# A change to a kernel

A Trainium2 kernel in raw Bass. Each change is traced through the code before it is run; then its result is given, and at the end why.

## The inputs

From the reference program:

~~~python
D_MODEL = 1024
BATCH = 1
SEQ = 1024
DEPTH = 1
DEC_BATCH = 8
DEC_SEQ = 1
PAST_LEN = 2048
PAGE_SIZE = 128
MLA_HEADS = 8
MLA_Q_RANK = 256
MLA_KV_RANK = 128
MLA_NOPE_DIM = 64
MLA_ROPE_DIM = 32
MLA_V_DIM = 64
MLA_LATENT = MLA_KV_RANK + MLA_ROPE_DIM
DIL_PATTERNS = ((128, 1), (512, 4), (2048, 16))
DIL_GROUP_HEADS = 4
DIL_HEADS = DIL_GROUP_HEADS * len(DIL_PATTERNS)
DIL_HEAD_DIM = 64
D_FF = 2816
ROPE_THETA = 10000.0
RMS_EPS = 1e-6
Q_BLOCK = 128
N_BRANCHES = 2
IN_SPLITS = (MLA_Q_RANK, MLA_KV_RANK, MLA_ROPE_DIM,
             DIL_HEADS * DIL_HEAD_DIM, DIL_HEADS * DIL_HEAD_DIM, DIL_HEADS * DIL_HEAD_DIM,
             N_BRANCHES * D_MODEL)
IN_COLS = sum(IN_SPLITS)
kernel_name = "mla_dilated_gated_macaron_step"
~~~

The reference program's inputs, by name, type and shape:

~~~text
x_prompt: float32 [1, 1024, 1024]
x_sample: float32 [8, 1, 1024]
cache_mla: float32 [1, 160, 128, 160]
cache_win0: float32 [1, 8, 128, 2, 4, 64]
cache_win1: float32 [1, 8, 512, 2, 4, 64]
cache_win2: float32 [1, 8, 2048, 2, 4, 64]
page_table: int32 [8, 16]
norm_ffn1: float32 [1, 1024]
ffn1_w_gate: float32 [1, 1024, 2816]
ffn1_w_up: float32 [1, 1024, 2816]
ffn1_w_down: float32 [1, 2816, 1024]
norm_mix: float32 [1, 1024]
w_in: float32 [1, 1024, 4768]
b_gate: float32 [1, 2048]
mla_q_norm: float32 [1, 256]
mla_kv_norm: float32 [1, 128]
mla_w_uq: float32 [1, 256, 768]
mla_w_uk: float32 [1, 128, 8, 64]
mla_w_uv: float32 [1, 128, 8, 64]
w_o_mla: float32 [1, 512, 1024]
w_o_dil: float32 [1, 256, 1024]
w_out: float32 [1, 1024, 1024]
norm_ffn2: float32 [1, 1024]
ffn2_w_gate: float32 [1, 1024, 2816]
ffn2_w_up: float32 [1, 1024, 2816]
ffn2_w_down: float32 [1, 2816, 1024]
norm_final: float32 [1024]
~~~

## The kernel

This version passes the check below. Parts that the changes do not touch are left out, as marked.

~~~python
from contextlib import ExitStack
import numpy as np
import concourse.bass as bass
from concourse import mybir
F32 = mybir.dt.float32
F32R = mybir.dt.float32r
BF16 = mybir.dt.bfloat16
U16 = mybir.dt.uint16
I32 = mybir.dt.int32
ALU = mybir.AluOpType
ACT = mybir.ActivationFunctionType
AX = mybir.AxisListType.X
P = 128
# ... lines 14 to 16 left out
NS = 8
# ... lines 18 to 27 left out
NG = 3
GH = 4
HD = 64
# ... lines 31 to 35 left out
MSCALE = float(96 ** -0.5)
DSCALE = float(HD ** -0.5)
# ... lines 38 to 42 left out
U_MIX = U_GATE + 16
U_OUT = U_MIX + KD
U_FFN2 = U_OUT + KD
N_UNIT = U_FFN2 + U_FFN
RING = 4
RAW = 2
UW = 1024
PW = 768
G_NORM = [0, 8, 16, 24]
G_Q, G_KV, G_BIAS = 32, 34, 35
N_GAIN = 51
N_DDS = NS + 2
N_DDX = N_DDS + 5
# ... lines 56 to 61 stand in the diff
    def by(self, instruction):
        instruction.then_inc(self.sem, 1)
        self.k += 1
        return self.base + self.k
    def loop(self, i, per):
        self.before = self.base + self.k
        self.base, self.k, self.per = i * per + self.before, 0, per
    def end(self, n):
        assert self.k == self.per, (self.k, self.per)
        self.base, self.k = self.before + n * self.per, 0
def build(nc, io):
    with ExitStack() as ctx:
        def sem(name):
            return ctx.enter_context(nc.semaphore(name))
# ... lines 76 to 89 left out
        st_max = sb("st_max", [P, 8])
# ... lines 91 to 101 left out
        def at(offset, name, shape, dt=F32):
            n = 4
            for s in shape[1:]:
                n *= s
            assert offset % 32 == 0 and offset + n <= ARENA, (name, offset, n)
            return nc.alloc_sbuf_tensor_at(name, shape, dt, offset=base + offset)
# ... lines 108 to 157 left out
        wukT = at(74496, "wukT", [64, MH * P])
        wuv = at(78592, "wuv", [P, MH * 64])
        qabs = at(80640, "qabs", [P, NS, MH])
        q_rope = at(80896, "q_rope", [32, NS, MH])
        s_tmp = at(81152, "s_tmp", [NS * MH, NS])
        s_stat = at(81184, "s_stat", [NS * MH, 8])
        s_new = at(81216, "s_new", [NS * MH, NS])
        s_newT = at(81248, "s_newT", [NS, NS * MH])
        ckv_nat = at(81504, "ckv_nat", [NS, P])
        olat = at(82016, "olat", [P, NS, MH])
        dprobs = at(24576, "dprobs", [NS * MH, PAST])
        dprobsT = at(32768, "dprobsT", [P, NPG, NS * MH])
        olatT = at(36864, "olatT", [MH, NS * P])
# ... lines 171 to 189 stand in the diff
        comb = at(26112, "comb", [P, 2, 8, 256])
        od_hi = at(66048, "od_hi", [P, 2, TOK], F32R)
        od_lo = at(74304, "od_lo", [P, 2, TOK], F32R)
        m_hi = at(0, "m_hi", [P, KD, TOK], F32R)
        m_lo = at(33024, "m_lo", [P, KD, TOK], F32R)
        sgt = at(115616, "sgt", [P, 2, 2, TW])
        gated = at(121248, "gated", [P, TW])
        ps = ctx.enter_context(nc.psum_tensor("ps", [P, 8, 512], F32))
        x_landed = [sem(f"x_landed{t}") for t in range(NT)]
        norm_const_landed = sem("norm_const_landed")
        const_landed = sem("const_landed")
        N_CONST = 8
        cleared = sem("cleared")
# ... lines 203 to 284 left out
        qd_landed = sem("qd_landed")
        dd_pe = sem("dd_pe")
        dd_v = sem("dd_v")
        dd_act = sem("dd_act")
        dd_pool = sem("dd_pool")
        g_landed = [sem(f"g_landed{s}") for s in range(2)]
        gs_ready = sem("gs_ready")
        gmax_done = sem("gmax_done")
        gneg_done = sem("gneg_done")
        gp_done = sem("gp_done")
        gT_ready = sem("gT_ready")
        gT_even = sem("gT_even")
# ... lines 297 to 303 stand in the diff
        oa_ready = sem("oa_ready")
        od_hi_done = sem("od_hi_done")
        od_done = sem("od_done")
        sg_landed = [sem(f"sg_landed{s}") for s in range(2)]
        y_ready = sem("y_ready")
        g_mulA = sem("g_mulA")
        g_mulB = sem("g_mulB")
        merged = sem("merged")
        m_hi_done = sem("m_hi_done")
        m_ready = sem("m_ready")
        out_ready = sem("out_ready")
        out_evac = sem("out_evac")
# ... lines 316 to 343 left out
        def group_tile(g, n):
            s, per = STRIDE[g], SEQ // P // STRIDE[g]
            first = n // per + (n % per) * P * s
            return slice(first, first + (P - 1) * s + 1, s)
# ... lines 348 to 353 left out
        def n_dve_read(c, t):
            return 3 * (c - 4) + t + 1
        N_VST = [sum(2 if j % 9 == 8 else 1 for j in range(s, 9 * NG, 2)) for s in range(2)]
        def n_rope_add(e):
            return 4 * (e // 3) + e % 3 + 1 + (e % 3 == 2)
        STEPS = [(h, i) for h in range(2) for i in range(8)]
        PT_GROUPS = []
        for s, (h, i) in enumerate(STEPS):
            for a in range(0, i + 1, 4):
                PT_GROUPS.append((s, a, min(4, i + 1 - a)))
        GROUP_OF = [[n for n, gr in enumerate(PT_GROUPS) if gr[0] == s] for s in range(16)]
        assert len(PT_GROUPS) == 24
# ... lines 366 to 372 stand in the diff
        block = ctx.enter_context(nc.Block())
        @block.sync
        def _(sp):
            def load_unit(n, s):
                sp.dma_start(raw[:, s], io["wstream"][bass.ds(n, 1)].rearrange("a p c -> p (a c)")
                             ).then_inc(w_landed[s], 16)
            def shift_window(g, first, n):
                src = win_in[g][:, bass.ds(first + 1, n)].rearrange("b w k h e -> b w (k h e)")
                dst = win_out[g][:, bass.ds(first, n)].rearrange("b w k h e -> b w (k h e)")
                sp.dma_start(dst, src).then_inc(win_copied, 16)
            def load_x(t):
                sp.dma_start(x[:, :, tile(t)], io["xT"].rearrange("m p t -> p m t")[:, :, tile(t)]
                             ).then_inc(x_landed[t], 16)
            load_x(0)
            sp.dma_start(ones[:], io["ones"]).then_inc(norm_const_landed, 16)
            sp.dma_start(gains[:], io["gains"]).then_inc(norm_const_landed, 16)
# ... lines 389 to 392 left out
            for dst, src in ((ident, "ident"), (identb.bitcast(U16), "identb"), (masks.bitcast(U16), "masks"),
                             (rope_m, "rope_m"), (rope_c, "rope_c"), (rope_s, "rope_s"), (seq_mask, "seq_mask"),
                             (pages, "pages")):
                sp.dma_start(dst[:], io[src]).then_inc(const_landed, 16)
# ... lines 397 to 403 left out
            for n in range(4 * N2 + RAW, U_MIX):
                sp.wait_ge(split_done, n - RAW + 1)
                load_unit(n, n % RAW)
                if n == 4 * N2 + RAW + 1:
                    sp.wait_ge(down_evac, 2 + 24 * NPAIR)
                    sp.dma_start(io["x_mid"], x[:].rearrange("p m t -> p (m t)")).then_inc(x_kept, 16)
            sp.wait_ge(proj_ready, 96)
            sp.dma_start(pw_raw[:], io["pairw"][0]).then_inc(pw_landed, 16)
# ... lines 412 to 415 left out
            for p in range(4):
                with sp.Fori(0, 2 * NPG) as j:
                    page = sp.value_load(pages[0:1, bass.ds(j + 2 * NPG * p, 1)], min_val=0,
                                         max_val=io["cache_mla"].shape[1] - 1)
                    sp.dma_start(latn[:, bass.ds(j + 2 * NPG * p, 1), :],
                                 io["cache_mla"][0, bass.ds(page, 1)].rearrange("a p c -> p a c")
                                 ).then_inc(latn_landed[p], 16)
                if p < 3:
                    sp.wait_ge(pw_split, p + 1)
                    sp.dma_start(pw_raw[:], io["pairw"][p + 1]).then_inc(pw_landed, 16)
            sp.wait_ge(om_done, 9)
            sp.dma_start(wukT[:], io["wukT"]).then_inc(dec_landed, 16)
            sp.dma_start(wuv[:], io["wuv"]).then_inc(dec_landed, 16)
            def load_group(g):
                sp.dma_start(q_g[g % 2][:], io["q_T"][g].rearrange("c p t -> p c t")).then_inc(g_landed[g % 2], 16)
                sp.dma_start(k_g[g % 2][:], io["k_T"][g].rearrange("c p t -> p c t")).then_inc(g_landed[g % 2], 16)
                sp.dma_start(v_g[g % 2][:], io["v_sub"][g].rearrange("(n p) c -> p n c", p=P)
# ... lines 433 to 436 left out
                sp.wait_ge(v_stored[s], 16 * N_VST[s])
            load_group(0)
            sp.wait_ge(snat_stored, 16 * 10)
            sp.wait_ge(latn_read, NS)
            for b in range(NS):
                sp.dma_start(q_b[:, b], io["q_nat"][b:b + 1].to_broadcast([P, NG * 256])).then_inc(kvd_landed[b], 16)
                for g, (w, d) in enumerate(GROUPS):
                    sp.dma_start(kv_d[:, g, b], win_in[g][b].rearrange("(i d) k h e -> d i (k h e)", d=d)[0]
                                 ).then_inc(kvd_landed[b], 16)
                if b == 1:
                    sp.wait_ge(om_done, 11)
                    for k, name in enumerate(("q_rows", "k_rows", "v_rows")):
# ... lines 449 to 467 stand in the diff
            sp.wait_ge(od_done, 5)
            for m in range(KD):
                for t in range(NT):
                    j = NT * m + t
                    if j >= 2:
                        sp.wait_ge(g_mulB, j - 1)
                    sp.dma_start(sgt[:, j % 2, :, 0:TILES[t][1]],
                                 io["gates"].rearrange("(a m) p t -> m p a t", a=2)[m][:, :, tile(t)]
                                 ).then_inc(sg_landed[j % 2], 16)
                if m == 1:
                    sp.wait_ge(od_done, 5)
                    sp.dma_start(x[:].rearrange("p m t -> p (m t)"), io["x_mid"]).then_inc(x_back, 16)
# ... lines 480 to 482 left out
            first = U_MIX + RAW + KD
            with sp.Fori(0, N1) as i:
                for k in range(4):
                    sp.wait_ge(split_done, 4 * i + (first + k - RAW + 1))
                    load_unit(4 * i + (first + k), (first + k) % RAW)
                shift_window(1, i * ROWS1, ROWS1)
            shift_window(0, 0, GROUPS[0][0] - 1)
            first += 4 * N1
            n_loop = (N_UNIT - first) // 4
            with sp.Fori(0, n_loop) as i:
                for k in range(4):
                    sp.wait_ge(split_done, 4 * i + (first + k - RAW + 1))
                    load_unit(4 * i + (first + k), (first + k) % RAW)
            for n in range(first + 4 * n_loop, N_UNIT):
                sp.wait_ge(split_done, n - RAW + 1)
                load_unit(n, n % RAW)
            for t in range(NT):
                sp.wait_ge(xn_done, 3 * 24 + KD * (t + 1))
                sp.dma_start(io["yT"].rearrange("m p t -> p m t")[:, :, tile(t)], x[:, :, tile(t)]
# ... lines 502 to 506 left out
        def _(pool):
# ... lines 508 to 527 left out
            def split_units(first, end):
                with pool.Fori(first // RING, end // RING) as i:
                    for k in range(RING):
                        split_unit(RING * i + k, k, 32 * i + 16 * (k // RAW + 1), RING * i + k - RING + 1)
            def split_straight(first, end):
                for n in range(first, end):
# ... lines 534 to 568 left out
            for b in range(NS):
                pool.wait_ge(kvd_landed[b], 64)
                if b >= 2:
                    pool.wait_ge(dd_v, b - 1)
                nc.gpsimd.tensor_tensor(qk_d[:, b % 2], kv_d[:, :, b, 0:256],
                                        q_b[:, b].rearrange("p (g c) -> p g c", g=NG), ALU.mult).then_inc(dd_pool, 1)
# ... lines 575 to 580 left out
        def _(pe):
            mm = nc.tensor.matmul
            def mm3(out, wh, wl, xh, xl, start, stop):
                a = mm(out, wh, xh, start=start, stop=False)
                mm(out, wh, xl, start=False, stop=False)
                return a, mm(out, wl, xh, start=False, stop=stop)
            def norm(q, t):
# ... lines 588 to 590 left out
                mm(ps[:, t, 0:TILES[t][1]], ones[:], acc[:, tile(t)], start=True, stop=True).then_inc(ss_ready, 1)
# ... lines 592 to 631 left out
            def ffn(w, n0, released):
# ... lines 633 to 635 left out
                with pe.Fori(0, (NPAIR - 1) // 2) as i:
                    for half in range(2):
                        s = 2 * half
                        n = 12 * i + (n0 + 4 + 6 * half)
                        gate_up(4 * i + (f0 + 2 + 2 * half), 0, n, s, 2)
                        gate_up(4 * i + (f0 + 3 + 2 * half), 1, n + 2, (s + 2) % 4, 2)
                        down(2 * i + (p0 + half), half, n + 4, s)
# ... lines 643 to 674 left out
            for g in range(NG):
# ... lines 676 to 678 left out
                for i in range(9):
# ... lines 680 to 682 left out
                    cols = group_tile(g, i) if i < 8 else slice(TOK - P, TOK)
                    out = ps[:, 6 + j % 2, 0:256]
                    for k in range(KD):
# ... lines 686 to 688 left out
                        a = mm(out, u_hi[:, k, cols], wh, start=k == 0, stop=False)
                        mm(out, u_lo[:, k, cols], wh, start=False, stop=False)
                        b = mm(out, u_hi[:, k, cols], wl, start=False, stop=k == KD - 1)
# ... lines 692 to 694 left out
                if g == 1:
                    pe.wait_ge(small_sq, 3)
                    pe.wait_ge(dve_read, n_dve_read(15, 2))
                    for t in range(NT):
                        mm(ps[:, t, 0:TILES[t][1]], ones[:], stage[:, 0, tile(t)], start=True, stop=False)
                        mm(ps[:, t, 0:TILES[t][1]], ones[:], stage[:, 1, tile(t)], start=False, stop=True
                           ).then_inc(small_ss, 1)
                    for t in range(NT):
                        mm(ps[:, 3 + t, 0:TILES[t][1]], ones[:], stage[:, 2, tile(t)], start=True, stop=True
# ... lines 704 to 723 left out
            with pe.Fori(0, 4) as i:
# ... lines 725 to 738 left out
                for c in range(2):
                    half = slice(512 * c, 512 * c + 512)
                    _, last = mm3(ps[:, 6 + c, :], pw_hi[:, 512:640], pw_lo[:, 512:640],
                                  ckv_hi[:, half], ckv_lo[:, half], True, True)
# ... lines 743 to 745 left out
                for n in range(8):
                    out = ps[:, n // 4, (n % 4) * P:(n % 4 + 1) * P]
                    cols = slice(n * P, n * P + P)
                    mm(out, ckv_hi[:, cols], pw_hi[:, 640:768], start=True, stop=False)
                    mm(out, ckv_lo[:, cols], pw_hi[:, 640:768], start=False, stop=False)
                    last = mm(out, ckv_hi[:, cols], pw_lo[:, 640:768], start=False, stop=True)
# ... lines 752 to 755 left out
                def scores(s):
# ... lines 757 to 759 left out
                    for a in range(0, n + 1, 4):
# ... lines 761 to 763 left out
                        last = mm(ps[:, bank, 0:w], qT[h][0:96, n * P:(n + 1) * P],
                                  kT[h][0:96, a * P:a * P + w], start=True, stop=not diag)
                        if diag:
                            last = mm(ps[:, bank, w - P:w], identb[:], masks[:, P:2 * P], start=False, stop=True)
# ... lines 768 to 777 left out
                def values(s):
# ... lines 779 to 783 left out
                    for k in range(n + 1):
                        last = mm(ps[:, 6 + s % 2, 0:HD], probsT[:, s % 2, k * P:(k + 1) * P],
                                  v_pair[:, k, h * HD:(h + 1) * HD], start=k == 0, stop=k == n)
# ... lines 787 to 822 left out
            for h in range(MH):
                last = mm(ps[:, 0, h * NS:(h + 1) * NS], wukT[:, h * P:(h + 1) * P], qs_all[0:64, h],
# ... lines 825 to 828 left out
            for u in range(4 * NS):
# ... lines 830 to 835 left out
                mm(out, z_hi[:, z], lt_hi[:, u % 4], start=b == 0, stop=False)
                mm(out, z_lo[:, z], lt_hi[:, u % 4], start=False, stop=False)
                mm(out, z_hi[:, z], lt_lo[:, u % 4], start=False, stop=False)
                mm(out, z_rope[:, z], krm[:, u % 4], start=False, stop=b == NS - 1).then_inc(lat_read, 1)
            mm(ps[0:64, 4, 0:NS], qabs[:].rearrange("p b h -> p (b h)"), ckv_s[:], start=True, stop=False)
            dm.by(mm(ps[0:64, 4, 0:NS], q_rope[:].rearrange("p b h -> p (b h)"), kr_s[:], start=False, stop=True))
# ... lines 842 to 850 left out
            for b in range(NS):
                out = ps[0:MH, b // 4, (b % 4) * P:(b % 4 + 1) * P]
                heads = slice(b * MH, (b + 1) * MH)
                mm(out, s_newT[:, heads], ckv_nat[:], start=True, stop=False)
                for j in range(NPG):
                    last = mm(out, dprobsT[:, j, heads], latn[:, b * NPG + j, 0:P], start=False, stop=j == NPG - 1)
# ... lines 857 to 862 left out
            for h in range(MH):
                last = mm(ps[(h % 2) * 64:(h % 2) * 64 + 64, 3 + h % 2, (h // 2) * NS:(h // 2 + 1) * NS],
                          wuv[:, h * 64:(h + 1) * 64], olat[:, :, h], start=True, stop=True)
            dm.by(last)
            dd = Tally(dd_pe)
            def dsampled(s):
                if s == DD_T:
                    pe.wait_ge(dd_v, N_DDS)
                    for g in range(NG):
                        last = nc.tensor.transpose(DD_S[g], s_d[:, g], ident[:])
                    dd.by(last)
                if s == DD_P:
                    pe.wait_ge(dd_v, N_DDP)
                    for g in range(NG):
# ... lines 877 to 895 stand in the diff
                    pe.wait_ge(g_landed[g % 2], 48 * (g // 2 + 1))
                if s >= 2:
                    pe.wait_ge(gp_done, s - 1)
                two = prev_tile(g, n)
                w = 2 * P if two else P
                k0 = (n - 1 if two else n) * P
                mask = masks[:, 0:2 * P] if two else masks[:, 2 * P:3 * P] if g == 2 else masks[:, P:2 * P]
                for j in range(GH):
                    h = SLOT_HEAD[j]
                    rows = slice(64 * (h % 2), 64 * (h % 2) + 64)
                    out = ps[:, 2 * (s % 2) + j // 2, 256 * (j % 2):256 * (j % 2) + w]
                    mm(out, q_g[g % 2][rows, h // 2, n * P:(n + 1) * P], k_g[g % 2][rows, h // 2, k0:k0 + w],
                       start=True, stop=False)
                    last = mm(out, identb[:], mask, start=False, stop=True)
                last.then_inc(gs_ready, 1)
            def gtransposes(s):
# ... lines 912 to 914 left out
                for half in range(2):
                    if s >= 1:
                        pe.wait_ge(gT_odd if half else gT_even, s)
                    for j in range(2 * half, 2 * half + 2):
                        for k in range(2 if two else 1):
                            c = 256 * (j % 2) + k * P
                            last = nc.tensor.transpose(ps[:, 4 + half, c:c + P],
                                                       gprobs[:, s % 2, 256 * j + k * P:256 * j + k * P + P], ident[:])
                    last.then_inc(gT_ready, 1)
            def gvalues(s):
                g, n = GSTEPS[s]
                two = prev_tile(g, n)
                pe.wait_ge(gT_even, s + 1)
                pe.wait_ge(gT_odd, s + 1)
                if s >= 2:
                    pe.wait_ge(go_kept, s - 1)
                for j in range(GH):
                    h = SLOT_HEAD[j]
                    for k in range(2 if two else 1):
                        kt = n - 1 + k if two else n
                        last = mm(ps[:, 6 + s % 2, j * HD:(j + 1) * HD],
                                  gprobsT[:, s % 2, 256 * j + k * P:256 * j + k * P + P],
                                  v_g[g % 2][:, kt, h * HD:(h + 1) * HD], start=k == 0, stop=k == (1 if two else 0))
                last.then_inc(go_ready, 1)
# ... lines 939 to 947 stand in the diff
            gvalues(23)
            pe.wait_ge(cb_v, N_CBV)
            for c in range(2):
                for n in range(8):
                    last = nc.tensor.transpose(ps[:, 2 * c + n // 4, (n % 4) * P:(n % 4 + 1) * P],
                                               comb[:, 0, n, c * P:(c + 1) * P], ident[:])
                    if n % 4 == 3:
                        last.then_inc(oa_ready, 1)
            pe.wait_ge(od_done, 5)
            for m in range(KD):
                n = U_MIX + m
                s = n % RING
# ... lines 960 to 998 left out
        def _(act):
# ... lines 1000 to 1007 left out
            def root(q, t):
# ... lines 1009 to 1011 left out
                A(rstd[:, tile(t)], ps[:, t, 0:TILES[t][1]], ACT.Sqrt, bias=eps[:], scale=1.0 / D
# ... lines 1013 to 1065 left out
            def ffn(w):
# ... lines 1067 to 1069 left out
                with act.Fori(0, (NPAIR - 1) // 2) as i:
                    for half in range(2):
                        for c in range(2):
                            hidden(4 * i + (f0 + 2 + 2 * half + c), c, 1 - half, 2 * i + (p0 + 1 + half))
# ... lines 1074 to 1076 left out
            def store_roped(c):
                g, w = divmod(c - 4, 4)
                act.wait_ge(rope_add, 4 * (c - 4) + 4)
                dst = io["q_T"] if w < 2 else io["k_T"]
# ... lines 1081 to 1107 left out
            def store_v(j):
                g, i = divmod(j, 9)
                act.wait_ge(v_evac, j + 1)
                if i < 8:
                    act.dma_start(io["v_sub"][g, i * P:(i + 1) * P], v_stage[:, j % 2]).then_inc(v_stored[j % 2], 16)
                else:
                    src = v_stage[120:128, j % 2]
                    act.dma_start(io["v_rows"].rearrange("(b h) (g e) -> b g h e", h=GH, g=NG)[:, g],
                                  src.rearrange("b (h e) -> b h e", h=GH)).then_inc(v_stored[j % 2], 16)
# ... lines 1117 to 1126 left out
            for k in range(2):
                for t in range(NT):
                    act.wait_ge(small_ss, 3 * k + t + 1 if k == 0 else 6)
                    dst = rq[:, tile(t)] if k == 0 else stage[:, 0, tile(t)]
                    A(dst, ps[:, 3 * k + t, 0:TILES[t][1]], ACT.Sqrt, bias=eps[:], scale=1.0 / (256 if k == 0 else P)
# ... lines 1132 to 1135 left out
            act.dma_start(io["ckv_T"], ckv[:]).then_inc(lat_stored, 16)
            act.dma_start(io["kr_T"], kr[64:96, :]).then_inc(lat_stored, 16)
            act.wait_ge(snat_evac, 3)
            nat = samp_nat[:].rearrange("b (g w) p -> b g (w p)", g=NG)
            act.dma_start(io["q_nat"].rearrange("b (g c) -> b g c", g=NG), nat[:, :, 0:256]).then_inc(snat_stored, 16)
            for g in range(NG):
                act.dma_start(win_out[g][:, GROUPS[g][0] - 1, 0].rearrange("b h e -> b (h e)"), nat[:, g, 256:512]
                              ).then_inc(snat_stored, 16)
                for name, c in (("q_rows", 0), ("k_rows", 256)):
                    act.dma_start(io[name].rearrange("(b h) (g e) -> b g h e", h=GH, g=NG)[:, g],
                                  nat[:, g, c:c + 256].rearrange("b (h e) -> b h e", h=GH)).then_inc(snat_stored, 16)
            P0 = 3 * N_CHUNK
            A0 = n_act_read(15, 2)
            with act.Fori(0, 4) as i:
                for k in range(4):
# ... lines 1151 to 1155 left out
                    for t in range(NT):
                        w = TILES[t][1]
                        act.wait_ge(proj_ready, 12 * i + (P0 + 3 * k + t + 1))
                        A(stage[:, slot, tile(t)], ps[:, 3 * (k % 2) + t, 0:w], ACT.Sigmoid,
                          bias=bias_col[:, k % 2:k % 2 + 1]).then_inc(act_read, 1)
                    act.wait_ge(act_read, 12 * i + (A0 + 3 * k + 3))
                    act.dma_start(io["gates"][bass.ds(4 * i + k, 1)].rearrange("a p t -> p (a t)"),
# ... lines 1163 to 1179 left out
            with act.Fori(0, 4) as i:
# ... lines 1181 to 1195 left out
                for s in range(16):
# ... lines 1197 to 1199 left out
                    A(probs[:, s % 2, 0:w], ps[:, 2 * (s % 2):2 * (s % 2) + 2, :].rearrange("p a c -> p (a c)")[:, 0:w],
                      ACT.Exp, bias=st_negm[:, s % 8:s % 8 + 1], scale=MSCALE,
                      accum_out=st_den[:, s % 8:s % 8 + 1]).then_inc(probs_done, 1)
# ... lines 1203 to 1218 left out
            da.by(A(dprobs[:], ps[0:64, 0:4, :].rearrange("p a c -> p (a c)"), ACT.Exp,
                    bias=s_stat[:, 3:4], scale=MSCALE, accum_out=s_stat[:, 4:5]))
            da.by(A(s_stat[:, 5:6], s_stat[:, 0:1], ACT.Exp, bias=s_stat[:, 3:4], scale=MSCALE))
# ... lines 1222 to 1228 left out
            def dsampled(s):
                if s == DD_X:
                    act.wait_ge(dd_v, N_DDX)
                    for g in range(NG):
                        dda.by(A(p_d[:, g], DD_S[g], ACT.Exp, bias=n_d[:, 5:6], scale=DSCALE,
                                 accum_out=n_d[:, 6 + g:7 + g]))
                    dda.by(A(n_d[:, 10:13], n_d[:, 0:3], ACT.Exp, bias=n_d[:, 5:6], scale=DSCALE,
                             accum_out=n_d[:, 9:10]))
            def gcopy_odd(s):
                two = prev_tile(*GSTEPS[s])
                act.wait_ge(gT_ready, 2 * s + 2)
                w = 256 if two else P
                A(gprobsT[:, s % 2, 512:1024].rearrange("p (j c) -> p j c", j=2)[:, :, 0:w],
                  ps[:, 5, :].rearrange("p (j c) -> p j c", j=2)[:, :, 0:w], ACT.Copy).then_inc(gT_odd, 1)
            act.wait_ge(om_done, 11)
            for s in range(24):
                dsampled(s)
                two = prev_tile(*GSTEPS[s])
                w = 256 if two else P
                act.wait_ge(gneg_done, s + 1)
# ... lines 1249 to 1256 stand in the diff
            gcopy_odd(23)
            act.wait_ge(cb_v, 3)
            A(wgt[:], wgt[:], ACT.Exp).then_inc(cb_act, 1)
            for c in range(4):
                act.wait_ge(oa_ready, c + 1)
                A(od_hi[:, c // 2, (c % 2) * 512:(c % 2) * 512 + 512], ps[:, c, :], ACT.Copy).then_inc(od_hi_done, 1)
            A(od_hi[:, :, SEQ:TOK], osd[:], ACT.Copy).then_inc(od_hi_done, 1)
            for j in range(NT * KD):
                m, t = divmod(j, NT)
                act.wait_ge(merged, j + 1)
                A(m_hi[:, m, tile(t)], m32[:, j % 3, 0:TILES[t][1]], ACT.Copy).then_inc(m_hi_done, 1)
            norm(2, lambda t, m: act.wait_ge(out_evac, NT * m + t + 1))
# ... lines 1269 to 1271 left out
        def _(dve):
# ... lines 1273 to 1276 left out
            def normalize(q, t, m):
# ... lines 1278 to 1285 left out
                V.scalar_tensor_tensor(dst, x[:, m, tile(t)], gains[:, G_NORM[q] + m:G_NORM[q] + m + 1],
                                       rstd[:, tile(t)], ALU.mult, ALU.mult).then_inc(xn_done, 1)
# ... lines 1288 to 1314 left out
            def hidden(f, c, par):
                for t in range(NT):
# ... lines 1317 to 1322 left out
                    V.tensor_tensor(h32[:, b, 0:w], ps[:, 3 + t, 0:w], silu[:, b, 0:w], ALU.mult).then_inc(h_mul, 1)
# ... lines 1324 to 1326 left out
            def add_down_block(p, j, m, t):
                dve.wait_ge(down_ready, 24 * p + (j + 2))
                V.scalar_tensor_tensor(x[:, m, tile(t)], ps[:, 6 + j % 2, 0:TILES[t][1]], 0.5, x[:, m, tile(t)],
                                       ALU.mult, ALU.add).then_inc(down_evac, 1)
# ... lines 1331 to 1333 left out
            def ffn(w):
# ... lines 1335 to 1337 left out
                with dve.Fori(0, (NPAIR - 1) // 2) as i:
                    for half in range(2):
                        for c in range(2):
                            hidden(4 * i + (f0 + 2 + 2 * half + c), c, 1 - half)
                        add_down(2 * i + (p0 + half))
# ... lines 1343 to 1347 left out
            for c in range(3, N_CHUNK):
                for t in range(NT):
# ... lines 1350 to 1352 left out
                    if c == 3:
# ... lines 1354 to 1356 left out
                        kt.by(V.tensor_tensor(rot[r, t % 2, 0:w], ps[0:32, bank, 0:w], rope_m[0:32, tile(t)], ALU.mult))
                        n = kt.by(V.tensor_tensor(swapped[r, t % 2, 0:w], ps[32:64, bank, 0:w], rope_m[32:64, tile(t)],
                                                  ALU.mult))
# ... lines 1360 to 1368 left out
                    V.tensor_tensor(rot[:, e % 2, 0:w], ps[:, bank, 0:w], rope_c[:, tile(t)], ALU.mult
                                    ).then_inc(dve_read, 1)
                    V.tensor_tensor(swapped[:, e % 2, 0:w], swapped[:, e % 2, 0:w], rope_s[:, tile(t)], ALU.mult
# ... lines 1372 to 1394 left out
            for k in range(2):
                r = rq[:] if k == 0 else stage[:, 0]
                for t in range(NT):
# ... lines 1398 to 1400 left out
                    for c in range(2 if k == 0 else 1):
                        z = cq[:, c, tile(t)] if k == 0 else ckv[:, tile(t)]
                        col = (G_Q if k == 0 else G_KV) + c
                        st.by(V.scalar_tensor_tensor(z, z, gains[:, col:col + 1], r[:, tile(t)], ALU.mult, ALU.mult))
# ... lines 1405 to 1417 left out
            with dve.Fori(0, 4) as i:
                mt.loop(i, 12)
                for h in range(2):
                    for t in range(NT):
# ... lines 1422 to 1426 left out
                        mt.by(V.tensor_tensor(ra[r, 0:w], ps[64:96, bank, 0:w], rope_m[64:96, tile(t)], ALU.mult))
                        n = mt.by(V.tensor_tensor(rb[r, 0:w], ps[96:128, bank, 0:w], rope_m[96:128, tile(t)], ALU.mult))
# ... lines 1429 to 1437 left out
                def row_max(s):
# ... lines 1439 to 1441 left out
                    V.tensor_reduce(st_max[:, s % 8:s % 8 + 1],
# ... lines 1443 to 1445 left out
                    V.tensor_scalar(st_negm[:, s % 8:s % 8 + 1], st_max[:, s % 8:s % 8 + 1], -MSCALE, None, ALU.mult
                                    ).then_inc(negmax_done, 1)
                def keep_o(s):
# ... lines 1449 to 1452 left out
                    V.tensor_scalar(o_pair[:, n, h * HD:(h + 1) * HD], ps[:, 6 + s % 2, 0:HD],
                                    st_rden[:, s % 8:s % 8 + 1], None, ALU.mult).then_inc(o_kept, 1)
# ... lines 1455 to 1468 left out
                for c in range(2):
                    half = slice(512 * c, 512 * c + 512)
                    dve.wait_ge(oT_ready, 2 * i + (c + 1))
                    V.tensor_scalar(om_hi[:, bass.ds(i, 1), half], ps[:, 4 + c:5 + c, :], 1.0, None, ALU.mult
                                    ).then_inc(om_hi_done, 1)
                    dve.wait_ge(om_hi_done, 2 * i + (c + 1))
                    V.tensor_tensor(om_lo[:, bass.ds(i, 1), half], ps[:, 4 + c:5 + c, :],
                                    om_hi[:, bass.ds(i, 1), half].bitcast(F32), ALU.subtract).then_inc(om_done, 1)
            mt.end(4)
# ... lines 1478 to 1497 left out
            dv.by(V.tensor_tensor(s_tmp[:], ps[0:64, 4, 0:NS], seq_mask[:], ALU.mult))
# ... lines 1499 to 1506 left out
            dv.by(V.tensor_scalar(s_stat[:, 3:4], s_stat[:, 2:3], -MSCALE, None, ALU.mult))
# ... lines 1508 to 1512 left out
            dv.by(V.tensor_scalar(s_new[:], seq_mask[:], s_stat[:, 5:6], s_stat[:, 7:8], ALU.mult, ALU.mult))
            dv.by(V.tensor_scalar(dprobs[:], dprobs[:], s_stat[:, 7:8], None, ALU.mult))
# ... lines 1515 to 1526 left out
            d = Tally(dd_v)
            def dsampled(s):
                if s < NS:
                    dve.wait_ge(dd_pool, s + 1)
                    d.by(V.tensor_reduce(s_d[:, :, s * GH:(s + 1) * GH],
                                         qk_d[:, s % 2].rearrange("p g (h e) -> p g h e", h=GH), axis=AX, op=ALU.add))
                if s == DD_N:
                    dve.wait_ge(qd_landed, 16 * 3)
                    n = d.by(V.tensor_tensor(qk_n[:], u_d[:, 0], u_d[:, 1], ALU.mult))
                    dve.wait_ge(dd_v, n)
                    d.by(V.tensor_reduce(n_d[:, 0:3], qk_n[:].rearrange("p (g e) -> p g e", g=NG), axis=AX,
                                         op=ALU.add))
                    assert d.k == N_DDS
                if s == DD_X - 1:
                    dve.wait_ge(dd_pe, 1)
                    for g in range(NG):
                        d.by(V.tensor_reduce(n_d[:, 3 + g:4 + g], DD_S[g], axis=AX, op=ALU.max))
                    dve.wait_ge(dd_v, d.k)
                    n = d.by(V.tensor_reduce(n_d[:, 13:14], n_d[:, 0:6], axis=AX, op=ALU.max))
                    dve.wait_ge(dd_v, n)
                    n = d.by(V.tensor_scalar(n_d[:, 5:6], n_d[:, 13:14], -DSCALE, None, ALU.mult))
                    assert n == N_DDX, n
                if s == DD_P - 1:
                    dve.wait_ge(dd_act, 4)
                    n = d.by(V.tensor_reduce(n_d[:, 14:15], n_d[:, 6:10], axis=AX, op=ALU.add))
                    dve.wait_ge(dd_v, n)
                    n = d.by(V.reciprocal(n_d[:, 15:16], n_d[:, 14:15]))
                    dve.wait_ge(dd_v, n)
                    n = d.by(V.tensor_scalar(n_d[:, 0:3], n_d[:, 10:13], n_d[:, 15:16], None, ALU.mult))
                    dve.wait_ge(dd_v, n)
                    for g in range(NG):
                        d.by(V.tensor_scalar(diag_d[:, g], ident[0:32, 0:32], n_d[:, g:g + 1], None, ALU.mult))
                    n = d.by(V.tensor_scalar(p_d[:], p_d[:], n_d[:, 15:16], None, ALU.mult))
                    assert n == N_DDP, n
# ... lines 1561 to 1588 stand in the diff
                dve.wait_ge(gT_ready, 2 * s + 1)
                V.tensor_copy(gprobsT[:, s % 2, 0:512].rearrange("p (j c) -> p j c", j=2)[:, :, 0:w],
                              ps[:, 4, :].rearrange("p (j c) -> p j c", j=2)[:, :, 0:w]).then_inc(gT_even, 1)
            gmax(0)
            for s in range(24):
                if s < 23:
                    gmax(s + 1)
                if s > 0:
                    gkeep(s - 1)
                gcopy_even(s)
                dsampled(s)
            gkeep(23)
            c = Tally(cb_v)
# ... lines 1602 to 1611 left out
            for g in range(NG):
                n = c.by(V.tensor_tensor(recs[:, g, :, 260:264], recs[:, g, :, 260:264], wgt[:, g], ALU.mult))
# ... lines 1614 to 1620 left out
            for g in range(NG):
                n = c.by(V.tensor_tensor(wgt[:, g], wgt[:, g], dsum[:, 0], ALU.mult))
            dve.wait_ge(cb_v, n)
            for g in range(NG):
                n = c.by(V.tensor_tensor(comb[:, min(g, 1)].rearrange("p n (j e) -> p n j e", j=GH),
                                         recs[:, g, :, 0:256].rearrange("p n (j e) -> p n j e", j=GH),
                                         wgt[:, g].unsqueeze(3).to_broadcast([P, 8, GH, HD]), ALU.mult))
# ... lines 1628 to 1632 left out
            for k in range(4):
                dve.wait_ge(od_hi_done, k + 1)
                half = slice((k % 2) * 512, (k % 2) * 512 + 512)
                V.tensor_tensor(od_lo[:, k // 2, half], ps[:, k, :], od_hi[:, k // 2, half].bitcast(F32), ALU.subtract
# ... lines 1637 to 1645 left out
            for j in range(NT * KD):
# ... lines 1647 to 1655 left out
                V.tensor_tensor(m32[:, j % 3, 0:w], ps[:, bank, 0:w], sgt[:, j % 2, 0, 0:w], ALU.mult).then_inc(g_mulA, 1)
                V.tensor_tensor(gated[:, 0:w], ps[:, bank + 1, 0:w], sgt[:, j % 2, 1, 0:w], ALU.mult).then_inc(g_mulB, 1)
# ... lines 1658 to 1678 left out
def weight_stream(w):
# ... lines 1680 to 1715 left out
    w_dil = w["w_o_dil"][0].reshape(GH, HD, D)[SLOT_HEAD].reshape(GH * HD, D)
# ... lines 1717 to 1735 left out
def tables():
    pos = np.concatenate([np.arange(SEQ), np.full(NS, PAST)]).astype(np.float32)
    def angles(dim):
        half = dim // 2
        inv = np.power(np.float32(10000.0), -np.arange(half, dtype=np.float32) * np.float32(2.0) / np.float32(dim))
        a = (pos[None, :] * inv[:, None].astype(np.float32)).astype(np.float32)
        return np.cos(a), np.sin(a)
    c, s = angles(HD)
# ... lines 1744 to 1756 left out
SCRATCH = {
    "q_T": (NG, 2, P, SEQ), "gates": (16, P, TOK), "x_mid": (P, KD * TOK), "rec": (NG, SEQ, 264), "q_nat": (NS, NG * 256),
    "q_rows": (NS * GH, NG * HD), "k_rows": (NS * GH, NG * HD), "v_rows": (NS * GH, NG * HD),
}
OUTPUTS = {
    "yT": (KD, P, TOK), "k_T": (NG, 2, P, SEQ), "v_sub": (NG, SEQ, 256), "ckv_T": (P, TOK), "kr_T": (32, TOK),
    "win0_out": (NS, 128, 2, GH, HD), "win1_out": (NS, 512, 2, GH, HD), "win2_out": (NS, 2048, 2, GH, HD),
}
def kernel(**inputs):
# ... lines 1766 to 1786 left out
    io = {}
    for name, a in arrays.items():
        io[name] = nc.dram_tensor(f"in_{name}", a.shape, mybir.dt.from_np(a.dtype), kind="ExternalInput").ap()
    for name, shape in SCRATCH.items():
        io[name] = nc.dram_tensor(f"scratch_{name}", shape, F32, kind="Internal").ap()
    for name, shape in OUTPUTS.items():
        io[name] = nc.dram_tensor(f"out_{name}", shape, F32, kind="ExternalOutput").ap()
    build(nc, io)
# ... lines 1795 to 1799 left out
    for g, (win, _) in enumerate(GROUPS):
# ... lines 1801 to 1805 left out
        kv = np.stack([k[SEQ - keep:].reshape(keep, GH, HD), v[SEQ - keep:].reshape(keep, GH, HD)], axis=1)
# ... lines 1807 to 1810 left out
~~~

## The check

Each version is built for the chip and then run in the instruction-level simulator with its race detector on. The run must end, and the outputs must be finite and agree with the reference within bounds. A version can fail by a data race, a semaphore race, a deadlock, NaN or inf, wrong values, a read of memory that it has not written, or a refusal by the build. The simulator fills memory that was never written with NaN and refuses most reads of bytes that still belong to an earlier tile.

## Change 1, to the kernel above

~~~diff
--- before.py
+++ after.py
@@ -56,6 +56,7 @@
 N_DDP = N_DDX + 7
 N_DDV = N_DDP + 5
 N_CBV = 17
+NREC = 8
 class Tally:
     def __init__(self, sem):
         self.sem, self.base, self.k = sem, 0, 0
@@ -171,19 +172,19 @@
         kv_d = at(115616, "kv_d", [P, NG, NS, 512])
         q_b = at(164768, "q_b", [P, NS, NG * 256])
         qk_d = at(189344, "qk_d", [P, 2, NG, 256])
-        u_d = at(69760, "u_d", [NS * GH, 3, NG * HD])
-        n_d = at(72064, "n_d", [NS * GH, 16])
-        qk_n = at(72128, "qk_n", [NS * GH, NG * HD])
-        s_d = at(72896, "s_d", [P, NG, NS * GH])
-        p_d = at(73280, "p_d", [NS * GH, NG, P])
-        pT_d = at(74816, "pT_d", [P, NG, NS * GH])
-        diag_d = at(75200, "diag_d", [NS * GH, NG, NS * GH])
+        u_d = at(73984, "u_d", [NS * GH, 3, NG * HD])
+        n_d = at(76288, "n_d", [NS * GH, 16])
+        qk_n = at(76352, "qk_n", [NS * GH, NG * HD])
+        s_d = at(77120, "s_d", [P, NG, NS * GH])
+        p_d = at(77504, "p_d", [NS * GH, NG, P])
+        pT_d = at(79040, "pT_d", [P, NG, NS * GH])
+        diag_d = at(79424, "diag_d", [NS * GH, NG, NS * GH])
         q_g = [at(24576 * s, f"q_g{s}", [P, 2, SEQ]) for s in range(2)]
         k_g = [at(24576 * s + 8192, f"k_g{s}", [P, 2, SEQ]) for s in range(2)]
         v_g = [at(24576 * s + 16384, f"v_g{s}", [P, 8, 256]) for s in range(2)]
         gprobs = at(49152, "gprobs", [P, 2, 1024])
         gprobsT = at(57344, "gprobsT", [P, 2, 1024])
-        rec = at(65536, "rec", [P, 4, 264])
+        rec = at(65536, "rec", [P, NREC, 264])
         recs = at(123872, "recs", [P, NG, 8, 264])
         wgt = at(25344, "wgt", [P, NG, 8, 4])
         dsum = at(25728, "dsum", [P, 2, 8, 4])
@@ -297,7 +298,7 @@
         gT_odd = sem("gT_odd")
         go_ready = sem("go_ready")
         go_kept = sem("go_kept")
-        rec_stored = [sem(f"rec_stored{s}") for s in range(4)]
+        rec_stored = [sem(f"rec_stored{s}") for s in range(NREC)]
         recs_landed = sem("recs_landed")
         cb_v = sem("cb_v")
         cb_act = sem("cb_act")
@@ -366,7 +367,8 @@
         GSTEPS = [(g, n) for g in range(NG) for n in range(8)]
         def by_sequence(z):
             return z.rearrange("p (b x) -> p b x", x=136)[:, :, 0:MH].rearrange("p b h -> p h b")
-        DD_N, DD_T, DD_X, DD_P, DD_LAST = 8, 9, 11, 13, 15
+        DD_N, DD_T, DD_X, DD_P, DD_LAST = 8, 9, 10, 11, 12
+        DD_PARTS = {DD_LAST: range(0, 3), DD_LAST + 2: range(3, 6), DD_LAST + 4: range(6, NS)}
         DD_S = [ps[0:32, 6, 256:384], ps[0:32, 6, 384:512], ps[0:32, 7, 256:384]]
         win_in = [io["cache_win0"], io["cache_win1"], io["cache_win2"]]
         win_out = [io["win0_out"], io["win1_out"], io["win2_out"]]
@@ -449,19 +451,19 @@
                         sp.dma_start(u_d[:, k], io[name]).then_inc(qd_landed, 16)
                     load_group(1)
             def load_records(g):
-                for k in range(4):
-                    sp.wait_ge(rec_stored[k], 16 * (6 if g == 2 else 4))
+                for k in range(NREC):
+                    sp.wait_ge(rec_stored[k], 16 * (3 if g == 2 else 2))
                 sp.dma_start(recs[:, g], io["rec"][g].rearrange("(n p) c -> p n c", p=P)).then_inc(recs_landed, 16)
             for s, (g, n) in enumerate(GSTEPS):
                 sp.wait_ge(go_kept, s + 1)
                 if s == 8:
                     load_group(2)
-                if s == DD_LAST + 2:
+                if s == DD_LAST + 6:
                     sp.wait_ge(dd_v, N_DDV)
                     for unit in (U_MIX, U_MIX + 1):
                         load_unit(unit, unit % RAW)
-                sp.dma_start(io["rec"][g][group_tile(g, n)], rec[:, s % 4]).then_inc(rec_stored[s % 4], 16)
-                if s == 20:
+                sp.dma_start(io["rec"][g][group_tile(g, n)], rec[:, s % NREC]).then_inc(rec_stored[s % NREC], 16)
+                if s == DD_LAST + 7:
                     load_records(0)
                     load_records(1)
             load_records(2)
@@ -877,19 +879,23 @@
                         last = nc.tensor.transpose(ps[:, 6, 256 + g * 32:256 + (g + 1) * 32], p_d[:, g],
                                                    ident[0:32, 0:32])
                     dd.by(last)
+                if s in DD_PARTS:
+                    pe.wait_ge(go_kept, s - 2)
                 if s == DD_LAST:
                     pe.wait_ge(dd_v, N_DDP + 1)
-                    out = ps[0:64, 7, 384:416]
-                    for g in range(NG):
-                        mm(out, u_d[:, 2, g * HD:(g + 1) * HD], diag_d[:, g], start=g == 0, stop=False,
-                           skip_group_check=True)
-                    for b in range(NS):
-                        for h in range(GH):
-                            r = b * GH + h
+                    for h in range(2):
+                        for g in range(NG):
+                            mm(ps[64 * h:64 * h + 64, 7, 384:416], u_d[:, 2, g * HD:(g + 1) * HD], diag_d[:, g],
+                               start=g == 0, stop=False, skip_group_check=True)
+                if s in DD_PARTS:
+                    for b in DD_PARTS[s]:
+                        for c in range(2):
+                            r = b * GH + 2 * c
                             for g in range(NG):
-                                last = mm(out[:, r:r + 1], kv_d[:, g, b, 256 + h * HD:256 + (h + 1) * HD],
-                                          pT_d[:, g, r:r + 1], start=False, stop=g == NG - 1, skip_group_check=True)
-                    dd.by(last)
+                                last = mm(ps[:, 7, 384 + r:386 + r], kv_d[:, g, b, 256 + c * P:256 + (c + 1) * P],
+                                          pT_d[:, g, r:r + 2], start=False, stop=g == NG - 1, skip_group_check=True)
+                    if b == NS - 1:
+                        dd.by(last)
             def gscores(s):
                 g, n = GSTEPS[s]
                 if n == 0:
@@ -939,9 +945,9 @@
             pe.wait_ge(om_done, 11)
             gscores(0)
             for s in range(24):
-                dsampled(s)
                 if s < 23:
                     gscores(s + 1)
+                dsampled(s)
                 if s > 0:
                     gvalues(s - 1)
                 gtransposes(s)
@@ -1249,8 +1255,8 @@
                 for j in range(GH):
                     last = A(gprobs[:, s % 2, 256 * j:256 * j + w],
                              ps[:, 2 * (s % 2) + j // 2, 256 * (j % 2):256 * (j % 2) + w], ACT.Exp,
-                             bias=rec[:, s % 4, 256 + j:257 + j], scale=DSCALE,
-                             accum_out=rec[:, s % 4, 260 + j:261 + j])
+                             bias=rec[:, s % NREC, 256 + j:257 + j], scale=DSCALE,
+                             accum_out=rec[:, s % NREC, 260 + j:261 + j])
                 last.then_inc(gp_done, 1)
                 if s > 0:
                     gcopy_odd(s - 1)
@@ -1561,28 +1567,29 @@
                 if s == DD_LAST - 1:
                     dve.wait_ge(dd_pe, 2)
                     d.by(V.tensor_copy(pT_d[:].rearrange("p g r -> p (g r)"), ps[:, 6, 256:256 + NG * 32]))
-                if s == DD_LAST + 1:
+                if s == DD_LAST + 5:
                     dve.wait_ge(dd_pe, 3)
                     for h in range(GH):
                         j = SLOT_HEAD.index(h)
+                        half = 64 * (h % 2)
                         n = d.by(V.tensor_copy(osd[64 * (j % 2):64 * (j % 2) + 64, j // 2],
-                                               ps[0:64, 7, 384:416].rearrange("p (b h) -> p h b", h=GH)[:, h]))
+                                               ps[half:half + 64, 7, 384:416].rearrange("p (b h) -> p h b", h=GH)[:, h]))
                     assert n == N_DDV, n
             def gmax(s):
                 two = prev_tile(*GSTEPS[s])
                 w = 256 if two else P
                 dve.wait_ge(gs_ready, s + 1)
-                if s >= 4:
-                    dve.wait_ge(rec_stored[s % 4], 16 * (s // 4))
+                if s >= NREC:
+                    dve.wait_ge(rec_stored[s % NREC], 16 * (s // NREC))
                 V.tensor_reduce(st_max[:, 4 * (s % 2):4 * (s % 2) + 4],
                                 ps[:, 2 * (s % 2):2 * (s % 2) + 2, :].rearrange("p a (j c) -> p (a j) c", j=2)[:, :, 0:w],
                                 axis=AX, op=ALU.max).then_inc(gmax_done, 1)
                 dve.wait_ge(gmax_done, s + 1)
-                V.tensor_scalar(rec[:, s % 4, 256:260], st_max[:, 4 * (s % 2):4 * (s % 2) + 4], -DSCALE, None, ALU.mult
+                V.tensor_scalar(rec[:, s % NREC, 256:260], st_max[:, 4 * (s % 2):4 * (s % 2) + 4], -DSCALE, None, ALU.mult
                                 ).then_inc(gneg_done, 1)
             def gkeep(s):
                 dve.wait_ge(go_ready, s + 1)
-                V.tensor_copy(rec[:, s % 4, 0:256], ps[:, 6 + s % 2, 0:256]).then_inc(go_kept, 1)
+                V.tensor_copy(rec[:, s % NREC, 0:256], ps[:, 6 + s % 2, 0:256]).then_inc(go_kept, 1)
             def gcopy_even(s):
                 two = prev_tile(*GSTEPS[s])
                 w = 256 if two else P
~~~

### Trace

1. The hunks in order.
 - `NREC = 8` is new.
 - `u_d` to `diag_d` move up by 4224 bytes, and `rec` grows from 4 to 8 slots.
 - `rec_stored` becomes 8 semaphores.
 - `DD_X`, `DD_P`, `DD_LAST` become 10, 11, 12. `DD_PARTS` assigns b 0..2 to step 12, 3..5 to 14 and 6..7 to 16.
 - SP: counts in `load_records`, unit loads at step 18, records at step 19, store slot `s % NREC`.
 - PE `dsampled`: new `go_kept` wait, diag term in two halves, value products 128 rows by 2 columns in bank 7, split by part.
 - PE loop: `gscores(s + 1)` now comes before `dsampled(s)`.
 - ACT and DVE: rec slots modulo 8, osd copy at step 17 from rows `half`.

2. Bytes. `rec` is 8*264*4 = 8448, so it ends at 65536+8448 = 73984, where `u_d` starts. Then u_d +2304 = 76288, n_d +64 = 76352, qk_n +768 = 77120, s_d +384 = 77504, p_d +1536 = 79040, pT_d +384 = 79424, diag_d ends at 79808. These are the written offsets, all multiples of 32. The block's offsets now cover all of those of `wukT` (74496..78592) and part of those of `wuv` (78592..80640). Both are operands of the earlier decode matmuls. `u_d` is loaded under `sp.wait_ge(om_done, 11)`; the exact increment that makes 11 is in lines left out. `od_lo` spans 74304..82560 and is written while the tail still needs `osd`, so `osd` is unlikely to sit there; its own line is left out.

3. Is `rec` free before `od_hi` (66048..74304) is written? `load_records(2)` waits 16*3 on each of 8 slots. 24 steps over 8 slots is 3 stores each, so every store has landed. `oa_ready` follows the combine of those records. Closed.

4. Slot reuse. `gmax(8)` waits `rec_stored[0] >= 16`, `gmax(16)` waits 32, `gmax(23)` waits `rec_stored[7] >= 32`. Each names the previous store of that slot. At SP step 19 the wait is 32 on every slot. Slots 0..3 may have a third store in flight, but `gmax(16..19)` already required 32 before those stores could be issued. No partial increments of two stores can mix, which is the hazard that the Trainium skill's DMA page describes.

5. `recs` (123872..149216) lies over `kv_d`. SP waits `dd_v >= N_DDV` at step 18 and loads at 19. N_DDV follows `dd_pe` 3, after the last read of kv_d. Ordered.

6. Tally counts. N_DDS = 10. At DVE step 9: 3+1+1 gives 15 = N_DDX. At step 10: 1+1+1+3+1 gives 22 = N_DDP. Step 11 gives 23, and step 17 adds 4 for 27 = N_DDV. The assertions hold.

7. Deadlock? PE iteration 9: gscores(10) needs `gp_done` 9, the exponentials of step 8. Its dsampled(9) needs dd_v 10 from DVE iteration 8. DVE 9 needs dd_pe 1, ACT 10 needs dd_v 15, DVE 10 needs dd_act 4, PE 11 needs dd_v 22, DVE 11 needs dd_pe 2, PE 12 needs dd_v 23. DVE 17 needs dd_pe 3 from PE 16. Each producer stands earlier, so no cycle appears.

8. New operands. `kv_d[:, g, b, 256 + c * P : ...]` is 128x128, with heads 2c and 2c+1 on its columns. The rhs `pT_d[:, g, r:r + 2]` has both heads' probabilities. Column r is right on rows 0..63 and column r+1 on rows 64..127. DVE reads rows `64 * (h % 2)` at column h, so the cross terms are never used. The diag term covers both halves. Shapes and start partitions 0 and 64 are legal.

9. Bank 7 before each part. At s = 12, `pe.wait_ge(go_kept, 10)` means gkeep(9), the last bank 7 reader, is done; gkeep(11) needs gvalues(11), issued later. Steps 14 and 16 match with gkeep(11) and gkeep(13). No collision there.

10. The DVE osd copy at step 17 reads bank 7. PE gvalues(17), also bank 7, waits `gT_even >= 18`, `gT_odd >= 18` and `go_kept >= 16`. gcopy_even(17) is issued before dsampled(17) on DVE. gcopy_odd(17) waits for nothing after gneg 19, which gmax(18) gave in the same DVE iteration. So no semaphore orders these copies against the PE writes in that bank. Bytes are disjoint (384:416 against 0:256). ACT must first run four exponentials of step 18 and a copy, so overlap in time is unlikely. A possible bank conflict, not a certain one.

11. Does the accumulation survive the split? At s = 12 the diag products run with `start=g == 0` over columns 384:416 of bank 7, both halves. All 32 columns hold the new token's term with bits set. Part 0 adds onto b 0..2, columns 384..395. Correct so far.

12. Then, in the same iteration, gvalues(11) writes `ps[:, 6 + s % 2, 0:256]`, with 6 + 1 = bank 7, and `start=k == 0`, on all 128 partitions. The Trainium skill's PSUM page says a first matmul clears the written bits of the entire 2 KiB bank in the quadrants it writes, keeping data. Columns 396..415 keep the diag term, but with bits clear.

13. At s = 14 the first product for b = 3 is `start=False`, g = 0. With clear bits it overwrites columns 396 and 397 instead of adding; g = 1 and 2 then add. The diag term is lost for b = 3, and likewise for b = 4 and 5. gvalues(13) clears bank 7 again; at s = 16, b = 6 and 7 find clear bits and lose theirs. b 0..2 are complete and stay, since data is not cleared. The removed form ran all b in one dsampled call, with no bank 7 start between.

14. Is the loss visible? The term is the new token's normalised weight times its value, for three groups, against about 387 keys. That is a finite share of several percent of the branch output for five of eight sequences. It passes through `osd`, `od_hi` and `od_lo` into the output. The hi and lo splitting suggests bounds much finer than this, though the bounds themselves are not printed.

15. Weighing. The bit clearing occurs on every schedule, because PE order fixes it: start at 12, gvalues(11), accumulate at 14. It raises no error of its own. The unordered bank 7 read at step 17 is possible but needs a rare overlap. Slots, counts and layout close. The forecast is finite wrong values in the decode rows of sequences 3 to 7.

Verdict before the run: it gives wrong values (chance of passing: 10 in 100).

### Result

The version failed with a data race.

~~~text
PsumBankConflict: PSUM bank conflict (core 0): PE WRITE(ps) and the earlier DVE READ(ps) both use PSUM bank 7, partitions 0-31, and nothing orders them: the earlier instruction is DVE instruction #1263 and engine PE is only synchronized with DVE instructions through #1260.
Prior Instruction I-13107 : DVE TensorCopy out=[dt.float32@osd_set+1024:[[16, 64], [1, 8]]] in=[dt.float32@ps_set+3970:[[4096, 64], [4, 8]]]  update:S[dd_v]++1
Current Instruction I-6723 :  PE Matmult wait:S[go_kept]>=16 out=[dt.float32@ps_set+3584:[[4096, 128], [1, 64]]] in=[dt.float32@v_g0_128_set+256:[[2048, 128], [1, 64]], dt.float32@gprobsT_131_set+1024:[[2048, 128], [1, 128]]] start_tensor_calc=True stop_tensor_calc=True tile_size=(128, 128) tile_position=(0, 0) 
~~~

## Trying a fix

Step 10 found it: bank 7, osd `TensorCopy` #1263, PE synchronized only through #1260, gvalues(17) waiting `go_kept` 16. Reading at step 16 puts gcopy_even(17), hence `gT_even` 18, behind the copies. Steps 12 and 13 also hold: each part must add its own diagonal columns after gvalues' clear.

~~~diff
--- before.py
+++ after.py
@@ -884,9 +884,10 @@
                 if s == DD_LAST:
                     pe.wait_ge(dd_v, N_DDP + 1)
+                if s in DD_PARTS:
+                    r0, r1 = GH * DD_PARTS[s][0], GH * (DD_PARTS[s][-1] + 1)
                     for h in range(2):
                         for g in range(NG):
-                            mm(ps[64 * h:64 * h + 64, 7, 384:416], u_d[:, 2, g * HD:(g + 1) * HD], diag_d[:, g],
-                               start=g == 0, stop=False, skip_group_check=True)
-                if s in DD_PARTS:
+                            mm(ps[64 * h:64 * h + 64, 7, 384 + r0:384 + r1], u_d[:, 2, g * HD:(g + 1) * HD],
+                               diag_d[:, g, r0:r1], start=g == 0, stop=False, skip_group_check=True)
                     for b in DD_PARTS[s]:
                         for c in range(2):
@@ -1568,5 +1569,5 @@
                     dve.wait_ge(dd_pe, 2)
                     d.by(V.tensor_copy(pT_d[:].rearrange("p g r -> p (g r)"), ps[:, 6, 256:256 + NG * 32]))
-                if s == DD_LAST + 5:
+                if s == DD_LAST + 4:
                     dve.wait_ge(dd_pe, 3)
                     for h in range(GH):
~~~

At step 16 gkeep(15) has already waited for gvalues(15), and gvalues(17) needs a later DVE copy, so bank 7 is ordered on both sides. `dd_pe` 3 comes earlier in PE step 16, so no cycle arises. Each part's start clears bits only; finished columns keep their data. The tally still ends at 27. What remains is a conflict in left-out lines, such as tensors under the moved block. Chance of passing: 87 in 100.

The patched version passed the check.

The run confirms the two hunks together, not each alone, and not on a chip. The patch cures: the read moves ahead of `gcopy_even(17)`, whose increment `gvalues(17)` already waits for, and the accumulation is reseeded per part. It gives up one step of delay before the read and adds twelve small products. By the printed waits, step `DD_LAST + 6` would also order the read, between `gkeep(17)` and `gcopy_even(19)`; that was not run.

## Why change 1 failed

The rule comes from the Trainium skill's PSUM page: two engines in one PSUM bank and quadrant must be ordered, even on disjoint columns. Before the change the copy ran at step 16, `DD_LAST + 1` with 15, so the wait for `gT_even` in `gvalues(17)` covered it.

The second rule is from the same page: a start clears the written bits of the whole bank in its quadrants, and the next product without one overwrites where the bits are still clear. One call for all `b` protected the sum.

On a chip, accesses that overlap in time raise `PSUM_COLLISION`, and the reader mostly gets wrong data.

The trace in hindsight. Step 10 found the exact pair and the missing order, but then weighed it by time: "overlap in time is unlikely", "A possible bank conflict, not a certain one". Step 15 ranked it below the lost term. The assumption left unchecked was that the race detector needs an actual overlap. The message instead objects because "nothing orders them". The missing order follows from program order and the printed waits, so it is the same on every run, and it is met before any output is compared.

Steps 11 to 13 name a second fault that follows from the PSUM page. Its effect on the outputs was not run, because no run had the read moved and the single seeding kept. The patched version does not have it: each part seeds its own columns, `384 + r0:384 + r1`, immediately before adding. The size argued in step 14 is an estimate and was not run.

To carry over. When a PSUM access moves to another pipeline step, find the nearest accesses by other engines to that bank and quadrant, before it and after it. Check that waits and program order, through a third engine if need be, lead from the end of the earlier access to the start of the later one. If they do not, forecast the race whatever the likely timing.
